# A change to a kernel

A Trainium2 kernel in raw Bass for eight cores. Each change is traced through the code before it is run; then its result is given, and at the end why.

## The inputs

From the reference program:

~~~python
D_MODEL = 1024
BATCH = 8
SEQ = 2048
DEPTH = 4
DEC_BATCH = 128
DEC_SEQ = 4
PAST_LEN = 16384
PAGE_SIZE = 128
N_AB = (DEPTH + 1) // 2
N_C = DEPTH // 2
D_POOL = D_MODEL // 2
POOL_WINDOWS = (2, 4, 8, 16)
N_POOL_GROUPS = len(POOL_WINDOWS)
POOL_GROUP = D_POOL // N_POOL_GROUPS
POOL_HIST = max(POOL_WINDOWS) - 1
D_GMLP = D_MODEL // 2
GMLP_CHUNK = 128
H_GMLP = 4
GMLP_HEAD = D_GMLP // H_GMLP
D_IN_AB = D_POOL + 2 * D_GMLP
D_MIX_AB = D_POOL + D_GMLP
D_CONV = D_MODEL
CONV_WIDTH = 31
CONV_HIST = CONV_WIDTH - 1
D_FF = 4 * D_MODEL
EPS = 1e-6
kernel_name = 'pool_gmlp_conformer_hybrid_step'
def setup_inputs(seed: int = 0) -> dict:
    key = jax.random.key(seed)
    ks = jax.random.split(key, 24)
    f32 = jnp.float32
    def nrm(k, shape, s):
        return s * jax.random.normal(k, shape, f32)
    return {
        'x_prompt': nrm(ks[0], (BATCH, SEQ, D_MODEL), 1.0),
        'x_sample': nrm(ks[1], (DEC_BATCH, DEC_SEQ, D_MODEL), 1.0),
        'state_pool': nrm(ks[2], (N_AB, DEC_BATCH, POOL_HIST, D_POOL), 1.0),
        'state_conv': nrm(ks[3], (N_C, DEC_BATCH, CONV_HIST, D_CONV), 0.5),
        'norm_mix': 1.0 + nrm(ks[4], (DEPTH, D_MODEL), 0.02),
        'norm_ffn': 1.0 + nrm(ks[5], (DEPTH, D_MODEL), 0.02),
        'norm_final': 1.0 + nrm(ks[6], (D_MODEL,), 0.02),
        'ab_w_in': nrm(ks[7], (N_AB, D_MODEL, D_IN_AB), D_MODEL ** -0.5),
        'ab_pool_w': nrm(ks[8], (N_AB, N_POOL_GROUPS, POOL_GROUP, POOL_GROUP), POOL_GROUP ** -0.5),
        'ab_pool_scale': 1.0 + nrm(ks[9], (N_AB, D_POOL), 0.02),
        'ab_ln_g': 1.0 + nrm(ks[10], (N_AB, D_GMLP), 0.02),
        'ab_ln_b': nrm(ks[11], (N_AB, D_GMLP), 0.02),
        'ab_ws': nrm(ks[12], (N_AB, H_GMLP, GMLP_CHUNK, GMLP_CHUNK), GMLP_CHUNK ** -0.5),
        'ab_bs': 1.0 + nrm(ks[13], (N_AB, H_GMLP, GMLP_CHUNK), 0.02),
        'ab_w_out': nrm(ks[14], (N_AB, D_MIX_AB, D_MODEL), D_MIX_AB ** -0.5),
        'c_w_pw1': nrm(ks[15], (N_C, D_MODEL, 2 * D_CONV), D_MODEL ** -0.5),
        'c_w_dw': nrm(ks[16], (N_C, CONV_WIDTH, D_CONV), CONV_WIDTH ** -0.5),
        'c_b_dw': nrm(ks[17], (N_C, D_CONV), 0.02),
        'c_ln_g': 1.0 + nrm(ks[18], (N_C, D_CONV), 0.02),
        'c_ln_b': nrm(ks[19], (N_C, D_CONV), 0.02),
        'c_w_pw2': nrm(ks[20], (N_C, D_CONV, D_MODEL), D_CONV ** -0.5),
        'ffn_w1': nrm(ks[21], (DEPTH, D_MODEL, D_FF), D_MODEL ** -0.5),
        'ffn_w2': nrm(ks[22], (DEPTH, D_FF, D_MODEL), D_FF ** -0.5),
    }
~~~

## The kernel

This version passes the check below. Parts that the changes do not touch are left out, as marked.

~~~python
import itertools
import numpy as np
import concourse.bass as bass
import concourse.mybir as mybir
from concourse.bass_utils import run_bass_kernel_spmd
F32 = mybir.dt.float32
BF16 = mybir.dt.bfloat16
AF = mybir.ActivationFunctionType
ALU = mybir.AluOpType
NCORES = 8
D = 1024
SEQ = 2048
NS = 64
NSEQ = 16
NTOK = SEQ + NS
# ... lines 16 to 18 left out
SLOT = 16384
NB = 32
# ... lines 21 to 26 left out
PC_PSCALE = 72
PC_BDW = 80
PC_LNG = 144
PC_LNB = 208
PC_ABG = 272
PC_N = 280
class Sched:
    def __init__(self, nc):
        self.nc = nc
        self.eng = dict(pe=nc.tensor, act=nc.scalar, dve=nc.vector, pool=nc.gpsimd, sp=nc.sync)
# ... lines 37 to 45 left out
    def _sem(self, src):
        if src not in self.sems:
            self.sems[src] = self.nc.alloc_semaphore("s_" + src)
            self.cnt[src] = 0
        return self.sems[src]
    def place(self, key, space, lo, n, group=None):
# ... lines 52 to 56 left out
        for k, (sp, a, b, g) in self.range.items():
# ... lines 58 to 74 left out
    def _wait(self, e, need):
        for s, c in need.items():
# ... lines 77 to 80 left out
            self.eng[e].wait_ge(self.sems[s], c)
# ... lines 82 to 90 left out
    def op(self, e, reads, writes, fn, after=()):
        self._wait(e, self._deps(reads, list(writes) + list(after)))
        ins = fn(self.eng[e])
        self.cnt[e] += 1
        ins.then_inc(self.sems[e], 1)
        self._commit([(e, self.cnt[e])], reads, writes)
    def dma(self, q, stream, reads, writes, fn, after=()):
# ... lines 98 to 104 left out
        for st, ins in zip(itertools.cycle(names), fn(turns)):
# ... lines 106 to 108 left out
    def final_wait(self, e="sp"):
# ... lines 110 to 113 left out
    def dma_start(self, **kw):
        return next(self.next).dma_start(**kw)
class Tl:
    def __init__(self, x0, n, sample=False):
        self.x0, self.n, self.sample = x0, n, sample
        self.blocks = ["s"] if sample else list(range(x0 // 256, (x0 + n) // 256))
    def xk(self, c=None):
        cs = range(8) if c is None else [c]
        return [("X", b, cc) for b in self.blocks for cc in cs]
    def ak(self, c=None):
        cs = range(8) if c is None else [c]
        return [("A", b, cc) for b in self.blocks for cc in cs]
def build_program(depth_run=DEPTH):
# ... lines 127 to 163 left out
    S = Sched(nc)
    def sb(name, shape, dt=F32):
        return nc.alloc_sbuf_tensor(name, list(shape), dt)
    X = sb("X", [128, 8, NTOK])
    A = sb("A", [128, 8 * NTOK], BF16)
    def At(tl, c):
        n = NS if tl.sample else 512
        lo = tl.x0 // 512 * 4096 + c * n + tl.x0 % 512
        return A[:, lo:lo + tl.n]
    ring = sb("ring", [128, 2, SLOT], BF16)
    pcols = sb("pcols_sb", [128, PC_N])
    ones_b = sb("ones_b", [128, 128], BF16)
    mask4 = sb("mask4_sb", [128, 32, 4], BF16)
    blk4 = sb("blk4_sb", [128, 128], BF16)
    eps_t = sb("eps_t", [128, 1])
    WORKB = 43520
    work = sb("work", [128, WORKB], mybir.dt.uint8)
    psum = nc.alloc_psum_tensor("psum", [128, 8, 512], F32)
# ... lines 182 to 193 left out
    def wbuf(key, off, shape, dt, subs=None, group=None):
# ... lines 195 to 206 left out
    bank_ctr = [0]
    def bank():
        b = bank_ctr[0] % 8
        bank_ctr[0] += 1
        return b
# ... lines 212 to 214 left out
    XT512 = [Tl(512 * t, 512) for t in range(4)] + [Tl(SEQ, NS, sample=True)]
# ... lines 216 to 222 left out
        out.append(e.dma_start(out=pcols[:], in_=pcols_d))
# ... lines 224 to 248 left out
    def load_unit(parts):
# ... lines 250 to 252 left out
        for j in range(NPART):
            st = "d_w%d_%d" % (s, j)
            S._sem(st)
            if j < len(parts):
# ... lines 257 to 262 left out
                nc.gpsimd.dma_start(out=dst, in_=src).then_inc(S.sems[st], 16)
# ... lines 264 to 270 left out
    def norm_apply(tl, rstd, gidx, dst_fn, dst_keys_fn, rkey, chunks=range(8)):
# ... lines 272 to 282 left out
            def mm(e, o=o, b=b):
                for k in range(8):
                    ins = e.matmul(psum[:, b, :n], lhsT=w[:, k, o * 128:(o + 1) * 128], rhs=At(tl, k),
                                   start=(k == 0), stop=(k == 7))
                return ins
# ... lines 288 to 302 left out
    def ffn_layer(layer, next_unit_loader, last, pre_slots, tail=None, late=None, ready=1):
        hid0 = wbuf(("hid", 0), 16384, [8, 512], BF16, 8)
        hid1 = wbuf(("hid", 1), 24576, [8, 512], BF16, 8)
        sq = wbuf(("f_sq",), 32768, [8, 256], BF16)
        rt = wbuf(("f_rt",), 36864, [256], F32)
# ... lines 308 to 314 left out
        def H(q, tl, slot, hooks=None):
# ... lines 316 to 323 left out
                def mm(e, j=j, b=b):
                    for k in range(8):
                        ins = e.matmul(psum[:, b, :n], lhsT=w1[:, k, j * 128:(j + 1) * 128],
                                       rhs=At(tl, k), start=(k == 0), stop=(k == 7))
                    return ins
# ... lines 329 to 336 left out
        def O(tl, slot, hb, hooks=None, lo=0, n=None):
# ... lines 338 to 345 left out
                def mm(e, o=o, b=b):
                    for j in range(8):
                        ins = e.matmul(psum[:, b, :n], lhsT=w2[:, j, o * 128:(o + 1) * 128], rhs=hids[hb][:, j, lo:lo + n],
                                       start=(j == 0), stop=(j == 7))
                    return ins
# ... lines 351 to 357 left out
        for q in range(4):
# ... lines 359 to 361 left out
            for ti, tl in enumerate(tiles):
                hooks = None
                if q == 0:
                    def n_sq(st):
                        S.op("act", st.xk(), [("f_sq",)],
                             lambda e: e.activation(out=sq[:, :, :st.n], in_=X[:, :, st.x0:st.x0 + st.n], func=AF.Square))
                    def n_mid(st):
                        n_ = st.n
                        b = bank()
                        def mm(e):
                            for c in range(8):
                                ins = e.matmul(psum[:, b, :n_], lhsT=ones_b[:], rhs=sq[:, c, :n_], start=(c == 0),
                                               stop=(c == 7))
                            return ins
                        S.op("pe", [("f_sq",), ("ones",)], [("ps", b)], mm)
                        S.op("act", [("ps", b), ("eps",)], [("f_rt",)],
                             lambda e: e.activation(out=rt[:, :n_], in_=psum[:, b, :n_], func=AF.Sqrt, scale=1.0 / D,
                                                    bias=eps_t[:, 0:1]))
                        S.op("dve", [("f_rt",)], [("f_rstd",)], lambda e: e.reciprocal(out=rstd[:, :n_], in_=rt[:, :n_]))
                    def n_app(st, chunks):
                        norm_apply(st, rstd, PC_NFFN + layer * 8,
                                   lambda c: At(st, c), lambda c: st.ak(c), rkey=("f_rstd",), chunks=chunks)
                    def subs_of(tn):
                        return [tn] if tn.sample else [XT256[tn.x0 // 256], XT256[tn.x0 // 256 + 1]]
                    if ready <= ti + 1 < len(tiles):
# ... lines 387 to 398 stand in the diff
                    hooks = final_pieces(tiles[ti - 2], sq, rt, rstd)
                hb = H(q, tl, slots[q], hooks)
                if pend is not None:
                    O(*pend, hooks=tail[ti - 2][1] if q == 3 and ti in (2, 3) and tail is not None else None)
# ... lines 403 to 424 left out
    invcnt = wbuf(("abp", 4), 8448, [4, 16], F32)
# ... lines 426 to 442 left out
    def ab_derive():
# ... lines 444 to 455 left out
        def mm(e):
            for hd in range(4):
                for lb in (lb_hi, lb_lo):
                    ins = e.matmul(psum[:, b, hd * 128:hd * 128 + 128], lhsT=lb[:, hd * 128:hd * 128 + 128],
                                   rhs=wmT[:, hd, :], start=(lb is lb_hi), stop=(lb is lb_lo), skip_group_check=True)
            return ins
        S.op("pe", [("lb_hi",), ("lb_lo",), ("wmT",)], [("ps", b)], mm)
# ... lines 463 to 473 stand in the diff
        def mms(hf):
            if hf == 0:
                got.append(bank())
            b = got[0]
            def mm(e):
                for c in range(4):
                    ins = e.matmul(psum[:, b, :n], lhsT=ones_b[:], rhs=sq[:, c, :n], start=(hf == 0 and c == 0),
                                   stop=(hf == 1 and c == 3), skip_group_check=True)
                return ins
            S.op("pe", [("a_sq",), ("ones",)] + ([("ps", b)] if hf else []), [("ps", b)], mm)
        def root():
            b = got[0]
            S.op("act", [("ps", b), ("eps",)], [("a_rt",)],
                 lambda e: e.activation(out=rt[:, :n], in_=psum[:, b, :n], func=AF.Sqrt, scale=1.0 / D,
                                        bias=eps_t[:, 0:1]))
        def recip():
            S.op("dve", [("a_rt",)], [("a_rt",)], lambda e: e.reciprocal(out=rt[:, :n], in_=rt[:, :n]))
        def app(chunks):
            norm_apply(tl, rt, gidx, lambda c: At(tl, c), lambda c: tl.ak(c), rkey=("a_rt",), chunks=chunks)
        return [lambda: sqr(0), lambda: (mms(0), sqr(1)), lambda: mms(1), root, recip,
                lambda: app(range(0, 4)), lambda: app(range(4, 8))]
    def ab_first(layer):
        out = []
        for tl in XT512[:2]:
            p = ab_norm(tl, PC_NMIX + layer * 8)
            out.append(({1: p[0], 3: p[1], 5: (lambda p=p: [f() for f in p[2:5]]), 7: p[5]}, {3: p[6]}))
        return out
    def ab_layer(i, layer, s_in, s_out):
        o = 14848
        a_ext, _ = wview(o, [4, 15 + 512], F32)
        for k_ in [("a_halo",)] + [("a_new", c) for c in range(4)]:
            S.place(k_, "W", o, 4 * 527 * 4, "aext")
        o += 4 * 527 * 4
        pb0 = wbuf(("pbuf", 0), o, [527], F32)
        pb1 = wbuf(("pbuf", 1), o + 2108, [527], F32)
        pbs = [pb0, pb1]
        o += 4216
        pooled = wbuf(("pooled",), o, [4, 512], BF16, 4)
        vnb = wbuf(("vnb",), o + 4096, [4, 512], BF16, 4)
        o += 8192
        st6 = wbuf(("st6",), o, [4, 6], F32, 4)
        mv = wbuf(("mv",), o + 96, [4, 2], F32, 4)
        vr = wbuf(("vr",), o + 128, [4], F32)
        vr_s = wbuf(("vr_s",), o + 144, [1], F32)
        st6_s = wbuf(("st6_s",), o + 148, [6], F32)
        mv_s = wbuf(("mv_s",), o + 172, [2], F32)
        o += 180
        pooled_s = wbuf(("pooled_s",), o, [4, NS], BF16, 4)
        a_cmp = wbuf(("a_cmp",), o + 512, [4, NS], F32, 4)
        def rbuf(key, s_, lo, shape, dt, subs=None):
            n_ = int(np.prod(shape))
            nb_ = n_ * (4 if dt == F32 else 2)
            ap = ring[:, s_, lo:lo + nb_ // 2]
            ap = ap.bitcast(F32) if dt == F32 else ap
            base = 2 * (s_ * SLOT + lo)
            if subs is None:
# ... lines 530 to 536 left out
        as_ext = rbuf(("as", s_in), s_in, 12800, [4, NSEQ, 19], F32, 4).rearrange("p (c s l) -> p c s l", c=4, l=19)
# ... lines 538 to 543 left out
        SMP = XT512[4]
# ... lines 545 to 554 left out
            def mm(e):
                for k in range(8):
                    ins = e.matmul(psum[:m, b, :], lhsT=At(tl, k)[:, sbk * 128:sbk * 128 + m], rhs=w_in[:, k, 1024:1536],
                                   start=(k == 0), stop=(k == 7))
                return ins
# ... lines 560 to 592 left out
            def mm(e):
                for k in range(8):
                    ins = e.matmul(psum[:, b, :n], lhsT=w_in[:, k, c * 128:(c + 1) * 128], rhs=At(tl, k),
                                   start=(k == 0), stop=(k == 7))
                return ins
# ... lines 598 to 607 left out
        def u_mm(tl, c):
            n = tl.n
            b = bank()
            def mm(e):
                for k in range(8):
                    ins = e.matmul(psum[:, b, :n], lhsT=w_in[:, k, 512 + c * 128:512 + (c + 1) * 128], rhs=At(tl, k),
                                   start=(k == 0), stop=(k == 7))
                return ins
            S.op("pe", tl.ak() + slot_keys(s_in, 2), [("ps", b)], mm)
            dst, key = (u_s[:, c, :], ("u_s", s_in, c)) if tl.sample else (u[:, c, :], ("u", s_out, c))
            S.op("act", [("ps", b)], [key], lambda e: e.activation(out=dst, in_=psum[:, b, :n], func=AF.Gelu))
        def window(tl, g):
            n = tl.n
            w = 2 ** (g + 1)
            if tl.sample:
                L, src, rk = 19, as_ext[:, g], [("as", s_in, g)]
                sl = lambda ap, lo, hi: ap[:, :, lo:hi]
                bufs = [ap[:, 0:NSEQ * 19].rearrange("p (s l) -> p s l", l=19) for ap in pbs]
                dst, kd = pooled_s[:, g, :].rearrange("p (s j) -> p s j", j=4), ("pooled_s", g)
            else:
                L, src, rk = 15 + n, a_ext[:, g], [("a_halo",), ("a_new", g)]
                sl = lambda ap, lo, hi: ap[:, lo:hi]
                bufs = pbs
                dst, kd = pooled[:, g, :], ("pooled", g)
            cur, ck, sh = src, rk, 1
            for step in range(g + 1):
                to, tk = bufs[step % 2], [("pbuf", step % 2)]
                lo = 2 * sh - 1
                S.op("pool", ck, tk,
                     lambda e, cur=cur, to=to, sh=sh, lo=lo: e.tensor_tensor(
# ... lines 638 to 651 stand in the diff
            if tl.sample:
                S.dma("sp", "d_st", [("a_cmp", c) for c in range(4)], [], lambda e: [
                    e.dma_start(out=nps_new[i].rearrange("(c p) t -> p c t", p=128), in_=a_cmp[:, :, :])])
            elif tl.x0 + tl.n == SEQ:
# ... lines 656 to 661 left out
        def pm(tl):
            n = tl.n
            for g in range(4):
                b = bank()
                src, key = (pooled_s[:, g, :], ("pooled_s", g)) if tl.sample else (pooled[:, g, :], ("pooled", g))
# ... lines 667 to 671 left out
        def gate(tl):
            n = tl.n
            for hd in range(4):
# ... lines 675 to 686 left out
                if tl.sample:
                    tv, tk = tmp_s.rearrange("p (s j) -> p s j", j=4), ("tmp_s", s_in)
                    pv = psum[:, b, :n].rearrange("p (s j) -> p s j", j=4)
                    bias = gbias[:, hd, 0:4].unsqueeze(1).to_broadcast([128, NSEQ, 4])
                    t1, uu, ku = tmp_s, u_s[:, hd, :], ("u_s", s_in, hd)
                else:
                    tv, tk = vf[:, hd, :].rearrange("p (k t) -> p k t", t=128), ("vf", s_out, hd)
                    pv = psum[:, b, :].rearrange("p (k t) -> p k t", t=128)
                    bias = gbias[:, hd, :].unsqueeze(1).to_broadcast([128, 4, 128])
                    t1, uu, ku = vf[:, hd, :], u[:, hd, :], ("u", s_out, hd)
                S.op("dve", [("ps", b), ("gbias",), ("const",)], [tk],
                     lambda e, tv=tv, pv=pv, bias=bias, g_=g_: e.scalar_tensor_tensor(
                         out=tv, in0=pv, scalar=pcols[:, g_:g_ + 1], in1=bias, op0=ALU.mult, op1=ALU.add))
                S.op("dve", [tk, ku], tl.ak(4 + hd),
                     lambda e, t1=t1, uu=uu, hd=hd: e.tensor_tensor(out=At(tl, 4 + hd), in0=t1, in1=uu, op=ALU.mult))
        def z(tl, extra, pooled_of=None):
            def at(k_):
                for fn_ in extra.get(k_, ()):
                    fn_()
            for sbk in range(4):
                at("v%d" % sbk)
                v_mm(tl, sbk, 128)
            v_root(tl)
            v_norm(tl)
            for c in range(4):
                at("a%d" % c)
                a_mm(tl, c)
            if pooled_of:
                pm(pooled_of)
            at("w")
            windows(tl)
            for c in range(4):
                at("u%d" % c)
                u_mm(tl, c)
            at("end")
        def with_norm(p):
            return {"v0": p[:1], "v2": p[1:2], "a1": p[2:5], "w": p[5:6], "end": p[6:7]}
# ... lines 724 to 732 left out
        T = XT512
        gm = PC_NMIX + layer * 8
        def run(pieces):
            for fn_ in pieces:
                fn_()
        gf = PC_NFFN + layer * 8
# ... lines 739 to 746 stand in the diff
            z(T[1], {"a2": p[:1], "u0": p[1:2], "u2": p[2:5], "end": p[5:]}, T[0])
        else:
            norms = [ab_norm(T[2], gm), ab_norm(T[3], gm), ab_norm(T[0], gf), ab_norm(T[1], gf)]
            z(T[0], with_norm(norms[0]))
            gate(T[0])
            z(T[1], with_norm(norms[1]), T[0])
        run(ab_norm(SMP, gm))
        proj_out(T[0], s_out, 0)
        gate(T[1])
        z(T[2], with_norm(norms[2]), T[1])
        proj_out(T[1], s_out, 0)
        gate(T[2])
        z_sample()
        z(T[3], with_norm(norms[3]), T[2])
        proj_out(T[2], s_out, 0)
# ... lines 762 to 777 stand in the diff
        def sqr(j):
            if j < len(subs):
                st = subs[j]
                S.op("act", st.xk(), [("c_sq",)],
                     lambda e: e.activation(out=sq[:, :, :ns], in_=X[:, :, st.x0:st.x0 + ns], func=AF.Square))
        def mms(j):
            if j >= len(subs):
                return
            if j == 0:
                got.append(bank())
            b = got[0]
            def mm(e):
                for c in range(8):
                    ins = e.matmul(psum[:, b, j * 256:j * 256 + ns], lhsT=ones_b[:], rhs=sq[:, c, :ns], start=(c == 0),
                                   stop=(c == 7))
                return ins
# ... lines 794 to 807 stand in the diff
        return [lambda: sqr(0), lambda: (mms(0), sqr(1)), lambda: (mms(1), fin())] + [
            lambda c=c: app(range(c, c + 2)) for c in (0, 2, 4, 6)]
# ... lines 810 to 815 left out
    def c_layer(i, layer, s_in, unit):
        oth = 1 - s_in
        hs = c_h()
# ... lines 819 to 824 left out
        for k_ in [("gp", "z"), ("gp", 0), ("gp", 1)]:
# ... lines 826 to 832 left out
        for k_, lo, n_ in (("h_s", 14336, 512), ("stg_s", 14848, 512), ("gl", 15360, 1024)):
# ... lines 834 to 836 left out
        mean = wbuf(("mean",), 18432, [256], F32)
        var = wbuf(("var",), 19456, [256], F32)
        csv = wbuf(("csv",), 20480, [NB, NSEQ], F32)
        ms = wbuf(("ms",), 22528, [NSEQ], F32)
        vs = wbuf(("vs",), 22592, [NSEQ], F32)
        s_b = wbuf(("s_b",), 22784, [512], BF16)
        s_q = wbuf(("s_q",), 23808, [512], BF16)
        lod_s = wbuf(("lod_s",), 22784, [8, NS], BF16)
        sqb = [wbuf(("sqb", j), 32512 + 512 * j, [256], BF16) for j in range(2)]
        cvb = [wbuf(("cvb", j), 33536 + 512 * j, [256], BF16) for j in range(2)]
        wP = wbuf(("wP",), 40960, [NB, ND, 4], BF16)
# ... lines 848 to 855 stand in the diff
        for s_ in range(2):
            for b_ in range(NB):
                S.place(("cv", s_, b_), "ring", s_ * 2 * SLOT + b_ * 1024, 1024)
        w2 = wbuf(("wpw2",), 0, [8, D], BF16)
# ... lines 860 to 863 left out
        def shuffle_in(cg):
            gp = gluP.rearrange("p (c i) s -> p c i s", i=4)
# ... lines 866 to 877 left out
        def build(blk):
            j = blk % 3
            S.op("dve", [("blk",), ("wP",)], [("dg", j)],
                 lambda e: e.tensor_tensor(out=dgs[j], in0=mask4[:].unsqueeze(1).to_broadcast([128, ND, 32, 4]),
                                           in1=wP[:, blk].unsqueeze(2).to_broadcast([128, ND, 32, 4]), op=ALU.mult))
# ... lines 883 to 904 left out
        def pw1_tile(t, extra, sample):
            tl = XT512[t]
            h = hs[t % 2]
            hk = [("h", t % 2, c) for c in range(8)] + slot_keys(s_in)
# ... lines 909 to 916 stand in the diff
                        for k in range(8):
                            ins = e.matmul(psum[:, b, :], lhsT=w1[:, k, o + c * 128:o + (c + 1) * 128],
# ... lines 919 to 942 left out
        def cvk(h, blk):
            return ("cv", slots[h], pos(blk))
        def pos(blk):
            return blk % 4 * 8 + blk // 4
        def pc(base, blk):
            c = base + i * NB + blk
            return pcols[:, c:c + 1]
        PS1, PS2, PSS = 5, 6, 7
        def conv(h, after=None):
            def stats(blk):
                j = blk % 2
                def mm(e):
                    e.matmul(psum[:, PS1, 0:256], lhsT=blk4[:], rhs=cvb[j], start=(blk == 0), stop=(blk == NB - 1),
                             skip_group_check=True)
                    return e.matmul(psum[:, PS2, 0:256], lhsT=blk4[:], rhs=sqb[j], start=(blk == 0),
                                    stop=(blk == NB - 1), skip_group_check=True)
# ... lines 959 to 993 left out
        def ln_stats(mean, var, km, kv, k1, k2, ap1, ap2):
# ... lines 995 to 997 left out
            S.op("dve", [k2, kv], [kv],
                 lambda e: e.scalar_tensor_tensor(out=var, in0=ap2, scalar=1.0 / D, in1=var, op0=ALU.mult,
                                                  op1=ALU.subtract))
            S.op("act", [kv, ("eps",)], [kv],
                 lambda e: e.activation(out=var, in_=var, func=AF.Sqrt, bias=eps_t[:, 0:1]))
        def ln_recip(var, kv):
# ... lines 1004 to 1021 stand in the diff
                     lambda e, x=x: e.activation(out=los[h][:, pos(x), :], in_=cvs[h][:, pos(x), :], func=AF.Silu,
                                                 scale=pc(PC_LNG, x), bias=pc(PC_LNB, x)))
        def ln_out(h, g):
            ks, _ = grp(h, g)
# ... lines 1026 to 1031 stand in the diff
            S.op("dve", [("ps", PSS), ("const",)], [("csv",)],
# ... lines 1033 to 1041 stand in the diff
                        ins = e.matmul(psum[:, b, 16 * x:16 * x + 16], lhsT=blk4[:], rhs=src[:, 16 * blk:16 * blk + 16],
                                       start=(blk == 0), stop=(blk == NB - 1), skip_group_check=True)
                return ins
            S.op("pe", [("s_b",), ("s_q",), ("blk",)], [("ps", b)], mm)
            ln_stats(ms, vs, ("ms",), ("vs",), ("ps", b), ("ps", b), psum[:, b, 0:16], psum[:, b, 16:32])
            ln_recip(vs, ("vs",))
        def smp_norm():
# ... lines 1049 to 1052 left out
        def smp_gain():
            for base, op in ((PC_LNG, ALU.mult), (PC_LNB, ALU.add)):
                S.op("dve", [("csv",), ("const",)], [("csv",)],
                     lambda e, base=base, op=op: e.tensor_tensor(out=csv, in0=csv, in1=bc(base), op=op))
        def smp_out():
# ... lines 1058 to 1065 left out
        def ffn_norm(st):
            got = []
            def sqr(hf):
                S.op("act", st.xk(), [("g_sq",)],
                     lambda e: e.activation(out=sq_f, in_=X[:, 4 * hf:4 * hf + 4, st.x0:st.x0 + 256], func=AF.Square))
            def mms(hf):
# ... lines 1072 to 1074 left out
                def mm(e):
                    for c in range(4):
                        ins = e.matmul(psum[:, b, :256], lhsT=ones_b[:], rhs=sq_f[:, c, :], start=(hf == 0 and c == 0),
                                       stop=(hf == 1 and c == 3), skip_group_check=True)
                    return ins
# ... lines 1080 to 1085 left out
            def app(chunks):
                norm_apply(st, rt_f, PC_NFFN + layer * 8, lambda c: At(st, c), lambda c: st.ak(c), rkey=("g_rt",),
                           chunks=chunks)
            return [lambda: sqr(0), lambda: (mms(0), sqr(1)), lambda: (mms(1), fin()), lambda: app(range(0, 3)),
                    lambda: app(range(3, 6)), lambda: app(range(6, 8))]
        def proj(t, extra):
# ... lines 1092 to 1098 stand in the diff
                    for k in range(8):
                        ins = e.matmul(psum[:, b, :n], lhsT=w2[:, k, o * 128:(o + 1) * 128], rhs=src[:, k],
                                       start=(k == 0), stop=(k == 7))
                    return ins
# ... lines 1103 to 1109 left out
        def spread(*lists):
            out = {}
            for start, pieces in lists:
                for j, fn_ in enumerate(pieces):
                    out.setdefault(start + j, []).append(fn_)
            return out
# ... lines 1116 to 1125 stand in the diff
        S.op("pool", [("gp", 0), ("gp", 1)], [("gp", "z")],
             lambda e: e.tensor_copy(gluP[:, :, 0:8], gluP[:, :, 256:264]))
        ln_recip(var, ("var",))
        for g in range(4):
            ln_sub(0, g, "pool")
        def mul(h, g):
# ... lines 1132 to 1145 stand in the diff
        pre = []
# ... lines 1147 to 1159 stand in the diff
        load_ffn(pre[0], 1, unit(0))
        s1 = load_ffn(None, 0, unit(1))
# ... lines 1162 to 1176 left out
    def final_pieces(tl, sq, rt, rstd):
        subs = [tl] if tl.n <= 256 else [XT256[tl.x0 // 256], XT256[tl.x0 // 256 + 1]]
        got = {}
        def sqr(st):
            S.op("act", st.xk(), [("f_sq",)],
                 lambda e: e.activation(out=sq[:, :, :st.n], in_=X[:, :, st.x0:st.x0 + st.n], func=AF.Square))
# ... lines 1183 to 1185 left out
            def mm(e):
                for c in range(8):
                    ins = e.matmul(psum[:, b, :n], lhsT=ones_b[:], rhs=sq[:, c, :n], start=(c == 0), stop=(c == 7))
                return ins
# ... lines 1190 to 1193 left out
        def app(st, c0):
# ... lines 1195 to 1204 left out
        if len(subs) == 1:
            return {0: lambda: sqr(a), 1: lambda: root(a), 2: lambda: app(a, 0), 3: lambda: app(a, 4)}
        b_ = subs[1]
        return {0: lambda: sqr(a), 2: lambda: root(a), 3: lambda: (app(a, 0), sqr(b_)), 4: lambda: app(a, 4),
# ... lines 1209 to 1219 stand in the diff
        i = layer // 2
        last = layer == depth_run - 1
        late = None
        if layer % 2 == 0:
            s_out = load_half(w_out_d[i].rearrange("(kc p) n -> p kc n", p=128))
# ... lines 1225 to 1235 left out
        def next_loader(layer=layer):
# ... lines 1237 to 1245 left out
    S.final_wait("sp")
    return nc
_PROGRAM = {}
def _consts():
    s = np.arange(128)
    maskT = (s[:, None] <= s[None, :]).astype(np.float32)
    q = np.arange(64)
    bd = ((q[:, None] // 4 == q[None, :] // 4) & (q[:, None] % 4 <= q[None, :] % 4)).astype(np.float32)
    inv = np.zeros((128, 4, 16), np.float32)
    for g, w in enumerate((2, 4, 8, 16)):
        inv[:, g, :] = 1.0 / np.minimum(np.arange(16) + 1, w)
    return maskT, bd, inv
def _col(v):
    v = np.asarray(v, np.float32)
    lead = v.shape[:-1]
    C = v.shape[-1] // 128
    return np.moveaxis(v.reshape(*lead, C, 128), -1, 0).reshape(128, -1)
def kernel(x_prompt, x_sample, state_pool, state_conv, norm_mix, norm_ffn, norm_final,
# ... lines 1264 to 1267 left out
    maskT, bd, inv = _consts()
# ... lines 1269 to 1296 left out
        sp = state_pool[:, c * NSEQ:(c + 1) * NSEQ]
# ... lines 1298 to 1322 left out
        return np.concatenate(outs, axis=1)
# ... lines 1324 to 1331 left out
~~~

## The check

Each version is built for the chip and then run in the instruction-level simulator with its race detector on. The run must end, and the outputs must be finite and agree with the reference within bounds. A version can fail by a data race, a semaphore race, a deadlock, NaN or inf, wrong values, a read of memory that it has not written, or a refusal by the build. The simulator fills memory that was never written with NaN and refuses most reads of bytes that still belong to an earlier tile. The race detector takes semaphore waits and drains, with what follows from them, as order. Queue order serves between TensorE's matmuls and transposes, except in the row-tile case below; on another engine it does not order a compute instruction's write after an earlier compute instruction's read, whatever the distance. It also counts as data races, when nothing orders them, two engines on one PSUM bank and 32-partition quadrant, reads included; two matmuls from different row tiles of one tiling mode into one bank and quadrant; and two Pool instructions in which different Q7 cores both read or both write the same 16 partitions, the cores being counted from each operand's start partition. A wait on an engine's compute instruction covers its earlier compute instructions. Most reads of SBUF or PSUM bytes last written under another tensor's name are refused, padding included.

## Change 1, to the kernel above

~~~diff
--- before.py
+++ after.py
@@ -387,12 +387,19 @@
                         sb_ = subs_of(tiles[ti + 1])
                         two = len(sb_) > 1
                         n_sq(sb_[0])
-                        hooks = {1: (lambda sb_=sb_: n_mid(sb_[0])),
-                                 2: (lambda sb_=sb_: n_app(sb_[0], range(0, 4))),
-                                 3: (lambda sb_=sb_, two=two: (n_app(sb_[0], range(4, 8)), n_sq(sb_[1]) if two else None)),
-                                 5: (lambda sb_=sb_, two=two: n_mid(sb_[1]) if two else None),
-                                 6: (lambda sb_=sb_, two=two: n_app(sb_[1], range(0, 4)) if two else None),
-                                 7: (lambda sb_=sb_, two=two: n_app(sb_[1], range(4, 8)) if two else None)}
+                        if ti == 0 and two:
+                            hooks = {1: (lambda sb_=sb_: (n_mid(sb_[0]), n_sq(sb_[1]))),
+                                     2: (lambda sb_=sb_: n_app(sb_[0], range(8))),
+                                     3: (lambda sb_=sb_: n_mid(sb_[1])),
+                                     4: (lambda sb_=sb_: n_app(sb_[1], range(0, 4))),
+                                     5: (lambda sb_=sb_: n_app(sb_[1], range(4, 8)))}
+                        else:
+                            hooks = {1: (lambda sb_=sb_: n_mid(sb_[0])),
+                                     2: (lambda sb_=sb_: n_app(sb_[0], range(0, 4))),
+                                     3: (lambda sb_=sb_, two=two: (n_app(sb_[0], range(4, 8)), n_sq(sb_[1]) if two else None)),
+                                     5: (lambda sb_=sb_, two=two: n_mid(sb_[1]) if two else None),
+                                     6: (lambda sb_=sb_, two=two: n_app(sb_[1], range(0, 4)) if two else None),
+                                     7: (lambda sb_=sb_, two=two: n_app(sb_[1], range(4, 8)) if two else None)}
                 if q == 3 and tail is not None and ti in (2, 3):
                     hooks = tail[ti - 2][0]
                 if q == 3 and last and ti >= 2:
@@ -463,11 +470,35 @@
         S.op("dve", [("ps", b), ("gbias",)], [("gbias",)],
              lambda e: e.tensor_tensor(out=gbias, in0=psum[:, b, :].rearrange("p (h t) -> p h t", t=128), in1=gbias,
                                        op=ALU.add))
+    def ab_norm_256(tl, gidx, rt):
+        sq = wview(8704, [8, 256], BF16)[0]
+        got = []
+        def sqr():
+            S.op("act", tl.xk(), [("a_sq",)],
+                 lambda e: e.activation(out=sq, in_=X[:, :, tl.x0:tl.x0 + 256], func=AF.Square))
+        def mms():
+            b = bank()
+            got.append(b)
+            def mm(e):
+                for c in range(8):
+                    ins = e.matmul(psum[:, b, :256], lhsT=ones_b[:], rhs=sq[:, c, :], start=(c == 0), stop=(c == 7))
+                return ins
+            S.op("pe", [("a_sq",), ("ones",)], [("ps", b)], mm)
+        def root():
+            b = got[0]
+            S.op("act", [("ps", b), ("eps",)], [("a_rt",)],
+                 lambda e: e.activation(out=rt[:, :256], in_=psum[:, b, :256], func=AF.Sqrt, scale=1.0 / D, bias=eps_t[:, 0:1]))
+            S.op("dve", [("a_rt",)], [("a_rt",)], lambda e: e.reciprocal(out=rt[:, :256], in_=rt[:, :256]))
+        def app():
+            norm_apply(tl, rt, gidx, lambda c: At(tl, c), lambda c: tl.ak(c), rkey=("a_rt",))
+        return [sqr, mms, root, app]
     def ab_norm(tl, gidx):
         sq = wbuf(("a_sq",), 8704, [4, 512], BF16)
         rt = wbuf(("a_rt",), 12800, [512], F32)
         n = tl.n
         got = []
+        if n == 256:
+            return ab_norm_256(tl, gidx, rt)
         def sqr(hf):
             S.op("act", tl.xk(), [("a_sq",)],
                  lambda e: e.activation(out=sq[:, :, :n], in_=X[:, hf * 4:hf * 4 + 4, tl.x0:tl.x0 + n], func=AF.Square))
@@ -638,14 +669,15 @@
                          out=sl(to, lo, L), in0=sl(cur, lo, L), in1=sl(cur, lo - sh, L - sh), op=ALU.add))
                 cur, ck, sh = to, tk, 2 * sh
             lo = 31 if tl.x0 == 0 else 15
-            S.op("pool", ck, ck,
-                 lambda e: e.tensor_scalar(out=sl(cur, lo, L), in0=sl(cur, lo, L), scalar1=1.0 / w, scalar2=None,
-                                           op0=ALU.mult))
             if tl.x0 == 0:
                 S.op("pool", ck + ABP[4:], ck,
                      lambda e: e.tensor_tensor(out=cur[:, 15:31], in0=cur[:, 15:31], in1=invcnt[:, g, :], op=ALU.mult))
+                S.op("pool", ck + rk, [kd],
+                     lambda e: e.tensor_tensor(out=dst[:, 0:16], in0=cur[:, 15:31], in1=src[:, 15:31], op=ALU.subtract))
+            dv = sl(dst, lo - 15, L - 15)
             S.op("pool", ck + rk, [kd],
-                 lambda e: e.tensor_tensor(out=dst, in0=sl(cur, 15, L), in1=sl(src, 15, L), op=ALU.subtract))
+                 lambda e: e.scalar_tensor_tensor(out=dv, in0=sl(cur, lo, L), scalar=1.0 / w, in1=sl(src, lo, L),
+                                                  op0=ALU.mult, op1=ALU.subtract))
         def windows(tl):
             for g in range(4):
                 window(tl, g)
@@ -739,8 +771,9 @@
         if layer == 0:
             run(ab_norm(XT256[0], gm))
             n1 = [ab_norm(XT256[j], gm) for j in (1, 2, 3)]
-            z(T[0], {"v2": n1[0], "a2": n1[1][:2], "u0": n1[1][2:] + n1[2][:2], "u2": n1[2][2:]})
-            ab_derive()
+            run(n1[0][:3])
+            z(T[0], {"v0": n1[0][3:], "a0": n1[1][:1], "a1": n1[1][1:3] + n1[2][:0], "a2": n1[1][3:],
+                     "w": [ab_derive] + n1[2][:1], "u1": n1[2][1:]})
             gate(T[0])
             norms = [None, ab_norm(T[2], gm), ab_norm(T[3], gm), ab_norm(T[0], gf)]
             p = norms[1]
@@ -762,16 +795,17 @@
         gate(T[3])
         gate(SMP)
         pm(SMP)
+        proj_out(SMP, s_out, 0)
         pm(T[3])
-        proj_out(SMP, s_out, 0)
         proj_out(T[3], s_out, 0)
     def qs(ap):
         return ap.rearrange("p (s q) -> p q s", q=4)
     def c_h():
         return [wbuf(("h", 0), 0, [8, 512], BF16, 8), wbuf(("h", 1), 8192, [8, 512], BF16, 8)]
-    def c_norm_pieces(layer, tl, dst, dkeys):
+    def c_norm_pieces(layer, tl, dst, dkeys, second=False):
         sq = wbuf(("c_sq",), 32768, [8, 256], BF16)
-        rt = wbuf(("c_rt",), 36864, [512], F32)
+        kr = ("c_rt2",) if second else ("c_rt",)
+        rt = wbuf(kr, 34560 if second else 36864, [512], F32)
         subs = [tl] if tl.sample else [XT256[tl.x0 // 256], XT256[tl.x0 // 256 + 1]]
         n, ns = tl.n, min(256, tl.n)
         got = []
@@ -794,14 +828,14 @@
             S.op("pe", [("c_sq",), ("ones",)], [("ps", b)], mm)
         def fin():
             b = got[0]
-            S.op("act", [("ps", b), ("eps",)], [("c_rt",)],
+            S.op("act", [("ps", b), ("eps",)], [kr],
                  lambda e: e.activation(out=rt[:, :n], in_=psum[:, b, :n], func=AF.Sqrt, scale=1.0 / D,
                                         bias=eps_t[:, 0:1]))
-            S.op("dve", [("c_rt",)], [("c_rt",)], lambda e: e.reciprocal(out=rt[:, :n], in_=rt[:, :n]))
+            S.op("dve", [kr], [kr], lambda e: e.reciprocal(out=rt[:, :n], in_=rt[:, :n]))
         def app(chunks):
             for c in chunks:
                 g = PC_NMIX + layer * 8 + c
-                S.op("dve", tl.xk(c) + [("c_rt",), ("const",)], [dkeys[c]],
+                S.op("dve", tl.xk(c) + [kr, ("const",)], [dkeys[c]],
                      lambda e, c=c, g=g: e.scalar_tensor_tensor(
                          out=dst[:, c, :n].rearrange("p (q s) -> p q s", q=4), in0=qs(X[:, c, tl.x0:tl.x0 + n]),
                          scalar=pcols[:, g:g + 1], in1=qs(rt[:, :n]), op0=ALU.mult, op1=ALU.mult))
@@ -848,8 +882,9 @@
         lods = [ap.rearrange("p (c r s) -> p c r s", c=8, r=4) for ap in (A[:, LOD:LOD + 8192], ring[:, oth, 8192:16384])]
         for g in range(4):
             S.place(("lod", 0, g), "A", 2 * LOD, 16384, "lod")
-            S.place(("lod", 1, oth, g), "ring", 2 * (oth * SLOT + 8192), 16384, "lod")
-        lodk = lambda h, g: ("lod", 0, g) if h == 0 else ("lod", 1, oth, g)
+            for r0 in (0, 128):
+                S.place(("lod", 1, oth, g, r0), "ring", 2 * (oth * SLOT + 8192), 16384, "lod")
+        lodk = lambda h, g: ("lod", 0, g)
         slots = [oth, s_in]
         cvs = [ring[:, s_, :].bitcast(F32).rearrange("p (b s) -> p b s", s=256) for s_ in slots]
         los = [ring[:, s_, :].rearrange("p (b s) -> p b s", s=512)[:, :, 0:256] for s_ in slots]
@@ -909,8 +944,6 @@
             for c in range(8):
                 for fn_ in extra.get(c, ()):
                     fn_()
-                if (t, c) in ((2, 2), (2, 5), (3, 3)):
-                    bank_ctr[0] += 2
                 b1, b2 = bank(), bank()
                 def mm(e, c=c, b1=b1, b2=b2):
                     for b, o in ((b2, 1024), (b1, 0)):
@@ -1004,18 +1037,21 @@
             S.op("dve", [kv], [kv], lambda e: e.reciprocal(out=var, in_=var))
         def ln_begin(h):
             ln_stats(mean, var, ("mean",), ("var",), ("ps", PS1), ("ps", PS2), psum[:, PS1, 0:256], psum[:, PS2, 0:256])
+        ALL = (0, 256)
         def grp(h, g):
-            ks = [cvk(h, x) for x in range(g, NB, 4)]
-            return ks, cvs[h][:, 8 * g:8 * g + 8, :]
-        def ln_sub(h, g, eng="dve"):
+            return [cvk(h, x) for x in range(g, NB, 4)], cvs[h][:, 8 * g:8 * g + 8, :]
+        def over(ap, r):
+            return ap[:, r[0]:r[1]].unsqueeze(1).to_broadcast([128, 8, r[1] - r[0]])
+        def ln_sub(h, g, eng="dve", r=ALL):
             ks, v = grp(h, g)
+            v = v[:, :, r[0]:r[1]]
             S.op(eng, ks + [("mean",)], ks,
-                 lambda e: e.tensor_tensor(out=v, in0=v, in1=mean.unsqueeze(1).to_broadcast([128, 8, 256]),
-                                           op=ALU.subtract))
-        def ln_mul(h, g):
+                 lambda e: e.tensor_tensor(out=v, in0=v, in1=over(mean, r), op=ALU.subtract))
+        def ln_mul(h, g, r=ALL):
             ks, v = grp(h, g)
+            v = v[:, :, r[0]:r[1]]
             S.op("dve", ks + [("var",)], ks,
-                 lambda e: e.tensor_tensor(out=v, in0=v, in1=var.unsqueeze(1).to_broadcast([128, 8, 256]), op=ALU.mult))
+                 lambda e: e.tensor_tensor(out=v, in0=v, in1=over(var, r), op=ALU.mult))
         def ln_silu(h, g):
             for x in range(g, NB, 4):
                 S.op("act", [cvk(h, x), ("const",)], [cvk(h, x)],
@@ -1026,6 +1062,17 @@
             S.dma("sp", "d_so%d%d" % (h, g), ks, [lodk(h, g)],
                   lambda e: [e.dma_start(out=lods[h][32 * g:32 * g + 32, :, r, :],
                                          in_=los[h][r::4, 8 * g:8 * g + 8, :]) for r in range(4)])
+        lou = wbuf(("lou", 0), 23808, [32, 128], BF16, 4)
+        def ln_silu_part(g, r):
+            for x in range(g, NB, 4):
+                p_ = pos(x) - 8 * g
+                S.op("act", [cvk(1, x), ("const",)], [("lou", 0, g)],
+                     lambda e, x=x, p_=p_: e.activation(out=lou[:, 8 * g + p_, :], in_=cvs[1][:, pos(x), r[0]:r[1]],
+                                                        func=AF.Silu, scale=pc(PC_LNG, x), bias=pc(PC_LNB, x)))
+        def ln_out_part(g, r):
+            S.dma(("sp", "pool"), "d_sp%d" % g, [("lou", 0, g)], [("lod", 1, oth, g, r[0])],
+                  lambda e: [e.dma_start(out=lods[1][32 * g:32 * g + 32, :, ph, r[0]:r[1]],
+                                         in_=lou[ph::4, 8 * g:8 * g + 8, :]) for ph in range(4)])
         bc = lambda base: pcols[:, base + i * NB:base + i * NB + NB].unsqueeze(2).to_broadcast([128, NB, NSEQ])
         flat = lambda ap: ap.rearrange("p b s -> p (b s)")
         def smp_cv():
@@ -1033,9 +1080,9 @@
                  lambda e: e.tensor_tensor(out=csv, in0=psum[:, PSS, :].rearrange("p (b s) -> p b s", s=NSEQ),
                                            in1=bc(PC_BDW), op=ALU.add))
             S.op("act", [("csv",)], [("s_q",)], lambda e: e.activation(out=s_q, in_=flat(csv), func=AF.Square))
-            S.op("dve", [("csv",)], [("s_b",)], lambda e: e.tensor_copy(s_b, flat(csv)))
+            S.op("act", [("csv",)], [("s_b",)], lambda e: e.activation(out=s_b, in_=flat(csv), func=AF.Copy))
         def smp_stats():
-            b = bank()
+            b = PSS
             def mm(e):
                 for x, src in ((0, s_b), (1, s_q)):
                     for blk in range(NB):
@@ -1092,7 +1139,8 @@
             tl = XT512[t]
             n = tl.n
             src = lod_s if tl.sample else lods[t // 2][:, :, :, t % 2 * 128:t % 2 * 128 + 128]
-            sk = [("lod_s",)] if tl.sample else [lodk(t // 2, g) for g in range(4)]
+            sk = ([("lod_s",)] if tl.sample else [("lod", 0, g) for g in range(4)] if t < 2
+                  else [("lod", 1, oth, g, 128 * (t - 2)) for g in range(4)])
             for o in range(8):
                 b = bank()
                 def mm(e, o=o, b=b):
@@ -1116,10 +1164,13 @@
         def hkeys(j):
             return [("h", j, c) for c in range(8)]
         nps = c_norm_pieces(layer, XT512[4], h_s, [("h_s", oth)] * 8)
-        bank_ctr[0] = 5
+        bank_ctr[0] = 4
         pw1_tile(0, spread((1, nps)), False)
-        pw1_tile(1, spread((0, c_norm_pieces(layer, XT512[2], hs[0], hkeys(0))),
-                           (6, [lambda: build(0), lambda: build(1)])), True)
+        n2 = c_norm_pieces(layer, XT512[2], hs[0], hkeys(0))
+        n3 = c_norm_pieces(layer, XT512[3], hs[1], hkeys(1), True)
+        pw1_tile(1, spread((1, n2[:1]), (3, n2[1:3] + [lambda: (n2[3](), n3[0]()), lambda: (n2[4](), n3[1]()),
+                                                       lambda: (n2[5](), n3[2]())]),
+                           (7, n2[6:]), (5, [lambda: build(0), lambda: build(1)])), True)
         conv(0)
         ln_begin(0)
         smp_cv()
@@ -1132,14 +1183,12 @@
             return lambda: ln_mul(h, g)
         def silu(h, g):
             return lambda: ln_silu(h, g)
-        def silu_out(h, g):
-            return lambda: (ln_silu(h, g), ln_out(h, g))
-        n3 = c_norm_pieces(layer, XT512[3], hs[1], hkeys(1))
-        pw1_tile(2, spread((0, n3[:2]), (2, [lambda: (n3[2](), smp_stats())]), (3, [mul(0, 0)]), (4, [silu(0, 0)]),
-                           (4, n3[3:]), (6, [mul(0, 1)]), (7, [silu(0, 1)])), False)
-        pw1_tile(3, spread((0, [smp_norm]), (1, [mul(0, 2), silu(0, 2)]), (3, [smp_gain, mul(0, 3)]),
-                           (5, [lambda: (ln_silu(0, 3), smp_out())]), (6, [lambda: build(0), lambda: build(1)])), False)
-        S.dma("pool", "d_wpw2", [], [("wpw2",)],
+        pw1_tile(2, spread((1, [lambda: (n3[3](), smp_stats()), mul(0, 0), silu(0, 0), mul(0, 1), silu(0, 1), mul(0, 2)]),
+                           (2, n3[4:])), False)
+        pw1_tile(3, spread((0, [silu(0, 2), smp_norm, mul(0, 3), lambda: (smp_gain(), ln_silu(0, 3))]),
+                           (5, [lambda: build(0), lambda: build(1)])), False)
+        smp_out()
+        S.dma("pool", "d_wpw2", [("gp", 1)], [("wpw2",)],
               lambda e: [e.dma_start(out=w2, in_=w_pw2_d[i].rearrange("(kc p) n -> p kc n", p=128))])
         for g in range(4):
             ln_out(0, g)
@@ -1147,13 +1196,13 @@
         conv(1, {8: lambda: pre.append(load_ffn(None, 0, unit(0)))})
         ln_begin(1)
         ln_recip(var, ("var",))
-        def sub(g):
-            return lambda: ln_sub(1, g)
-        def rest(g):
-            return lambda: (ln_mul(1, g), ln_silu(1, g), ln_out(1, g))
-        sub(0)()
-        proj(0, spread((0, [rest(0)]), (2, [sub(1), rest(1)]), (5, [sub(2), rest(2)])))
-        proj(1, spread((0, [sub(3), rest(3)])))
+        def rest(g, r):
+            return lambda: (ln_mul(1, g, r), ln_silu_part(g, r), ln_out_part(g, r))
+        def chain(r):
+            return [f_ for g in range(4) for f_ in (lambda g=g: ln_sub(1, g, "dve", r), rest(g, r))]
+        ca, cb = chain((0, 128)), chain((128, 256))
+        proj(0, spread((0, ca)))
+        proj(1, spread((0, cb)))
         proj(4, {})
         proj(2, spread((0, ffn_norm(XT256[0]))))
         proj(3, spread((0, ffn_norm(XT256[1]))))
@@ -1209,11 +1258,11 @@
                 5: lambda: root(b_), 6: lambda: app(b_, 0), 7: lambda: app(b_, 4)}
     nxt = {}
     load_x(1, XT256[1], [])
+    ab_tables(0)
     nxt[0] = mixer_unit(0)
-    ab_tables(0)
     load_x(2, XT256[2], [])
+    ab_gains(0)
     load_x(3, XT256[3], [])
-    ab_gains(0)
     for t in (2, 3, 4):
         load_x(t + 2, XT512[t], [])
     for layer in range(depth_run):
~~~

### Trace

1. The diff, in order.
   - FFN hooks for `ti == 0 and two`: same pieces, earlier. Touches `f_sq`, `f_rt`, `f_rstd`.
   - `ab_norm_256`: one-pass norm for 256-token tiles, on `a_sq`, `a_rt` and one bank.
   - `window`: the scale is folded into a Pool `scalar_tensor_tensor`.
   - Layer 0: `ab_derive` moves to "w".
   - `proj_out(SMP...)` moves before `pm(T[3])`.
   - `c_norm_pieces`: second root buffer `c_rt2` at 34560.
   - `lod` keys of half 1 are split by column range.
   - `pw1_tile`: bank skips removed; the counter starts at 4.
   - `ln_sub` and `ln_mul` take a column range.
   - New `lou`, `ln_silu_part`, `ln_out_part` and streams `d_sp0..3`.
   - `smp_cv` copies on ScalarE; `smp_stats` uses bank 7.
   - `proj` keys, tile schedules, a `gp` read on the `wpw2` load, prologue order.

2. FFN hooks. Is `sq` overwritten before it is summed? Hook 1 runs `n_mid(sb_[0])`, whose matmul reads `f_sq`, then `n_sq(sb_[1])`, whose write of `f_sq` waits for it. Hook 2 applies all 8 chunks from `rstd`; hook 3 rewrites `rstd` afterwards. The tile is complete by hook 5.

3. `ab_norm_256`. `sq` is [8,256] bf16, 4096 bytes at 8704; the registered buffer is [4,512] bf16, also 4096 bytes, same key. There are now four pieces. Slices: `n1[0][:3]` before `z`, `n1[0][3:]` at v0, ahead of the first `v_mm`, so block 1 of A is written in time. `n1[1]`: sqr at a0, mms and root at a1, app at a2. `n1[2]`: sqr at w, the rest at u1. Each root of `a_rt` follows the previous app. Blocks 2 and 3 are both ready before `z(T[1])`. `[:0]` is empty and harmless. Besides `run(ab_norm(XT256[0], gm))`, which is also 256, other uses of `ab_norm` have n of 512 or 64.

4. `window`, first tile, n = 512, L = 527, lo = 31. `cur[:, 15:31]` is multiplied by `invcnt`, then `dst[:, 0:16]` gets cur minus src. The unscaled rest: `dv = dst[:, 16:512]`, inputs 31:527, 496 columns each, times 1/w minus src. Middle tile: lo = 15, `dst[:, 0:512]`. Sample: `sl(dst, 0, 4)` with inputs 15:19, shape [128,16,4]. All columns are written once with the old value. Pool touches only SBUF here, and the operation is the arithmetic VectorE already does under this name. The Trainium skill does not say that GpSimd lacks it; that remains a small build risk.

5. `ab_derive` at "w". Its scratch addresses are in left-out lines. It formerly ran after `z(T[0])`, with `vnb`, `pooled` and `u` live. At "w", `pbuf` and `u` are not written yet, `n1[1]` is finished and `n1[2]` has not begun. The newly live data is `a_new`. The printed lines show no scratch over it. `gate(T[0])`, which reads `gbias`, is still later.

6. `proj_out(SMP)` follows `gate(SMP)` and `pm(SMP)`, so the sample's A columns are complete; `pm(T[3])` writes other columns.

7. `c_rt2` spans 34560 to 36608, inside `c_sq` (32768 to 36864). Does one destroy the other? Tile 1 hooks: c=1 n2[0]; c=3 n2[1]; c=4 n2[2]; c=5 n2[3], n3[0]; c=6 n2[4], n3[1]; c=7 n2[5], n3[2], then n2[6]. n3[2] runs `mms(1)`, the last read of `c_sq`, before `fin` writes `c_rt2`; overlapping ranges are registered. n2[6] reads `c_rt`, at 36864, which is untouched.
   Does `c_rt2` survive `conv(0)` until n3[3:] in tile 2? `sqb` and `cvb` end at 33536 + 1024 = 34560, exactly its start. `wP` is at 40960, above `c_rt2`; the exact placement of the three diagonals is left out. No printed write meets `c_rt2`. `hs[1]` is written only in tile 2, which reads `hs[0]`.

8. Banks. n2 holds one bank from c=3 to c=4, n3 from c=6 to c=7. The pairs taken between are fewer than eight calls. The second half's `start=True` clears bits, not data (the Trainium skill, PSUM page), so columns 0:256 keep finished sums. `smp_stats` on bank 7: `smp_cv` has read PSS already, and `ln_stats` reads bank 7 right after the matmuls, all under `("ps", 7)`.

9. Sample path. `s_b` by ScalarE is a legal SBUF copy to bf16. `smp_stats` at tile 2 c=1, `smp_norm` at tile 3 c=1, `smp_gain` at c=3, `smp_out` after the tile: same order. `mul` precedes each `silu` of its group: (0,2) mul at tile 2 c=6, silu at tile 3 c=0; (0,3) c=2 then c=3. The `wpw2` load writes 0 to 16384 over `h0` and `h1`, ordered by range; the extra read only adds waits.

10. Half 1. `lou` is [32,128] bf16, 8192 bytes, 23808 to 32000, clear of `lod_s` (ends 23808) and `sqb` (32512). It shares bytes with `s_q` and the diagonals, both dead after `conv(1)`. `pos(x) = 8*g + x//4`, so row `8*g + p_` is right. DMA: source `lou[ph::4, 8g:8g+8, :]` is [32,8,128]; destination [32,8,128] at phase `ph`, columns r. With four `ph` and both ranges `lods[1]` is full. `mean` and `var` stay unwritten throughout both chains.

11. Semaphore question: stream `d_sp0` carries range 0 and then range 128. Can `proj(2)`'s wait be met by the second's increments? The Trainium skill's DMA page warns that two DMAs in flight on one semaphore do this. But `ln_silu_part(0, (128,256))` writes `("lou", 0, 0)`, which the first DMA reads, so ScalarE waits for its full count before writing, and the second DMA waits for ScalarE. They are never in flight together. The tuple of queues has machinery in `turns` and `names`; those lines are left out.

12. `proj(2)` reads keys with 0, `proj(3)` with 128, matching `r[0]`. `proj(0)` and `proj(1)` read `("lod", 0, g)`. Each chain has eight pieces, o = 0 to 7, so all are issued before `proj(2)`. Old `cv` data in slot `oth` was read out by `ln_out(0, g)` before `lods[1]` is written. The split keys register the full byte range, so a later weight load waits for all readers.

13. Prologue: only issue order changes; the tables are still issued before the layer runs.

14. Weighing: no traced place fails. The riskiest new access is `c_rt2` inside `c_sq` held across `conv(0)`; the `mms(1)`-before-`fin` order and the 34560 end of `cvb` close it. The remaining doubt is hidden scratch of `ab_derive` and the Pool instruction's acceptance. The forecast is a pass.

Verdict before the run: it passes the check (chance of passing: 77 in 100).

### Result

The version was refused by the build.

~~~text
ValueError: I-302: Engine Pool is invalid for TensorScalarPtr instruction. Must be DVE. A scalar_tensor_tensor runs only on the Vector engine (DVE), and the compiler refuses the program. Use nc.vector.scalar_tensor_tensor
  line 683, in windows: window(tl, g)
  line 678, in window: S.op("pool", ck + rk, [kd],
  line 93, in op: ins = fn(self.eng[e])
  line 679, in <lambda>: lambda e: e.scalar_tensor_tensor(out=dv, in0=sl(cur, lo, L), scalar=1.0 / w, in1=sl(src, lo, L),
~~~

## Trying a fix

The message names the last instruction of `window`: the lambda at line 679, reached from `S.op("pool", ...)` at line 678. `op` picks `self.eng["pool"]`, which is `nc.gpsimd`, so the folded `scalar_tensor_tensor` is issued on Pool; the build admits that instruction only on the Vector engine. The deleted pair, `tensor_scalar` then `tensor_tensor`, was accepted there. Step 4 saw this as a small build risk and let it stand. A repair must put the fused scale and subtract on VectorE; restoring the pair would undo the fold. Both inputs and `dst` lie in SBUF, and the key lists `ck + rk` and `[kd]` give the cross-engine waits. The other printed `scalar_tensor_tensor` calls already run on `dve`; the 16-column subtract is a `tensor_tensor` and may stay on Pool.

~~~diff
--- before.py
+++ after.py
@@ -676,5 +676,5 @@
                      lambda e: e.tensor_tensor(out=dst[:, 0:16], in0=cur[:, 15:31], in1=src[:, 15:31], op=ALU.subtract))
             dv = sl(dst, lo - 15, L - 15)
-            S.op("pool", ck + rk, [kd],
+            S.op("dve", ck + rk, [kd],
                  lambda e: e.scalar_tensor_tensor(out=dv, in0=sl(cur, lo, L), scalar=1.0 / w, in1=sl(src, lo, L),
                                                   op0=ALU.mult, op1=ALU.subtract))
~~~

VectorE accepts the instruction with the same operands, and the arithmetic is unchanged. It waits for Pool's last write of `pbuf` and of `dst[:, 0:16]`; the next Pool write of that `pbuf` waits for its read, and every wait looks back in program order, so no cycle arises. The build stopped in layer 0's first windows, so later parts of the change, with `lou`, `c_rt2` and the bank order, are still unbuilt and carry the remaining risk. Chance of passing: 76 in 100.

The patched version passed the check.

The pass confirms that the engine was the fault and that the later parts of the change, unbuilt until then, meet the check; the patched version was not run on a chip. The patch cures the fault for the check and keeps the folded scale and subtract. It gives up running all of `window` on Pool: Pool's next write of that `pbuf` now waits for VectorE's read. No other printed line needs mending. The waits that the try relies on are worked out in lines of `Sched` that are left out; the pass bears them out for the check.

## Why change 1 failed

The deciding rule comes from the message: the fused operation belongs to VectorE alone, whatever its shapes or addresses. Before the change, `window` was protected because its scale was a separate `tensor_scalar` and its subtract a `tensor_tensor`, both of which the build takes on Pool.

On a chip. The build refuses this version, so no program exists and nothing reaches a chip.

The trace in hindsight. The forecast was wrong at step 4. It traced the columns of `window` correctly, then let the engine question go with "the operation is the arithmetic VectorE already does under this name" and called the rest "a small build risk". That another engine performs the operation says nothing about Pool. The printed code gave a warning: every printed `scalar_tensor_tensor` in the passing kernel, in `gate`, `ln_stats` and `c_norm_pieces`, goes through `"dve"`. The change was the first printed use on Pool. The code made it suspect, and only the message makes it certain.

Step 14's "no traced place fails" falls with step 4. It still listed the doubt, but ranked `c_rt2` as the riskiest access, above an instruction whose legality had never been closed. The patched version kept `c_rt2` as it was and passed.

To carry over. A `scalar_tensor_tensor` must be issued on VectorE; on Pool the build refuses it, whatever its shape. When a change issues any instruction on an engine where no earlier line does, check that the engine accepts it before tracing its columns.
